# A change to a kernel

A Trainium2 kernel in raw Bass. Each change is traced through the code before it is run; then its result is given, and at the end why.

## The inputs

From the reference program:

~~~python
D_MODEL = 1024
BATCH = 1
SEQ = 256
DEPTH = 1
DEC_BATCH = 1
DEC_SEQ = 2048
PAST_LEN = 256
GRID_W = 64
CONV_DIM = 512
CONV_WIDTH = 31
N_HEADS = 8
QK_NOPE = 64
QK_ROPE = 32
V_DIM = 64
Q_LORA = 256
KV_LORA = 128
N_EXPERTS = 16
EXPERT_FF = 512
EC_FACTOR = 2
ROPE_BASE = 10000.0
Q_BLOCK = 128
EPS = 1e-6
IN_SIZES = (2 * CONV_DIM, Q_LORA, KV_LORA, QK_ROPE, 2 * D_MODEL)
IN_COLS = sum(IN_SIZES)
IN_SPLITS = tuple(int(s) for s in np.cumsum(IN_SIZES)[:-1])
kernel_name = 'hybrid_conformer_mla_ec_moe_diffusion_step'
~~~

The reference program's inputs, by name, type and shape:

~~~text
x_prompt: float32 [1, 256, 1024]
x_sample: float32 [1, 2048, 1024]
cache_ckv: float32 [1, 1, 256, 128]
cache_kpe: float32 [1, 1, 256, 32]
c: float32 [1, 1024]
c_ctx: float32 [1024]
w_ada: float32 [1, 1024, 6144]
b_ada: float32 [1, 6144]
norm1: float32 [1, 1024]
w_in: float32 [1, 1024, 3488]
conv_dw: float32 [1, 31, 512]
conv_dw_b: float32 [1, 512]
conv_ln_g: float32 [1, 512]
conv_ln_b: float32 [1, 512]
w_conv_out: float32 [1, 512, 1024]
q_norm: float32 [1, 256]
w_qb: float32 [1, 256, 768]
kv_norm: float32 [1, 128]
w_kvb: float32 [1, 128, 1024]
w_o_mla: float32 [1, 512, 1024]
w_out: float32 [1, 1024, 1024]
norm2: float32 [1, 1024]
w_router: float32 [1, 1024, 16]
w_e_gate: float32 [1, 16, 1024, 512]
w_e_up: float32 [1, 16, 1024, 512]
w_e_down: float32 [1, 16, 512, 1024]
final_norm: float32 [1024]
~~~

## The kernel

This version passes the check below. Parts that the changes do not touch are left out, as marked.

~~~python
from contextlib import ExitStack
import numpy as np
import concourse.bass as bass
from concourse import mybir
F32 = mybir.dt.float32
F32R = mybir.dt.float32r
BF16 = mybir.dt.bfloat16
U32 = mybir.dt.uint32
ACT = mybir.ActivationFunctionType
ALU = mybir.AluOpType
AX = mybir.AxisListType
P = 128
D = 1024
KD = D // P
S = 2048
PR = 256
T = S + PR
PAST = 256
KEYS = PAST + T
BLK = 512
# ... lines 21 to 27 left out
NOPE, ROPE, DV = 64, 32, 64
HQ = NOPE + ROPE
QL, KVL = 256, 128
E = 16
FF = 512
CAP = 2 * S // E
CAPP = 2 * PR // E
LIST = 64
# ... lines 36 to 51 left out
class Scope:
    def __init__(self, nc, ctx, tag):
        self.nc, self.ctx, self.tag, self.numbers = nc, ctx, tag, []
        ctx.callback(self.zero_sems)
    def sb(self, name, shape, dt=F32):
        return self.ctx.enter_context(self.nc.sbuf_tensor(f"{self.tag}_{name}", shape, dt))
    def ps(self, name, shape):
        return self.ctx.enter_context(self.nc.psum_tensor(f"{self.tag}_{name}", shape, F32))
    def sem(self, name):
        sem = self.ctx.enter_context(self.nc.semaphore(f"{self.tag}_{name}"))
        self.numbers.append(sem.num)
        return sem
# ... lines 64 to 77 left out
def front_phase(nc, t, hT_hi, hT_lo, w_first, ident, silu, kept):
    AU = 16
    NBL = len(BLOCKS)
    PAIRS = T // P // 2
# ... lines 82 to 87 left out
    OUT = FRONT_OUT + [(j, b) for j in range(2, J) if KINDS[j] in "mg" for b in range(NBL)]
# ... lines 89 to 92 left out
    PO = 3
    with ExitStack() as ctx:
# ... lines 95 to 113 left out
        po = p.ps("po", [P, PO, BLK])
# ... lines 115 to 118 left out
        x_ld = [kept.enter_context(nc.semaphore(f"fr_x_ld{k}")) for k in range(4)]
# ... lines 120 to 124 left out
        zero_done, half_a, half_d, turned = (p.sem(n) for n in ("zero_done", "half_a", "half_d", "turned"))
# ... lines 126 to 201 left out
                def squares(q):
                    for u in range(2):
                        i = 2 * q + u
                        act.wait_ge(x_ld[i % 4], 16 * (i // 4) + 16)
                        wait(act, sq_done, i)
                        act.activation(junk, x[:, i % 4], ACT.Square, accum_out=sumsq[:, q % 2, u:u + 1]).then_inc(sq_done, 1)
                    act.wait_ge(ms_done, q + 1)
                    act.activation(root[:, q % 2], meansq[:, q % 2], ACT.Sqrt).then_inc(root_done, 1)
# ... lines 210 to 483 left out
def latents_phase(nc, t, V, ident, raw, room, other, wc_hi, wc_lo):
    NBL = len(BLOCKS)
    RING, PO, SA, SD = 2, 5, 4, 2
    TILES = [n // P for _, n in BLOCKS]
    OUT = []
# ... lines 489 to 510 left out
        sq, diag = p.sb("sq", [P, 3, BLK]), p.sb("diag", [P, 2, BLK])
        turned = p.sb("turned", [P, 2, BLK])
# ... lines 513 to 515 left out
        ones = raw[:, KEYS + T - P:KEYS + T]
# ... lines 517 to 520 left out
        po = p.ps("po", [P, PO, BLK])
# ... lines 522 to 596 left out
                def squares(b):
                    n = BLOCKS[b][1]
                    act.wait_ge(lat_ld[b % RING], 16 * (b // RING) + 16)
                    wait(act, csum_done, b)
                    act.activation(sq[:, :, 0:n], lat[:, b % RING, :, 0:n], ACT.Square).then_inc(sq_done, 1)
# ... lines 602 to 807 left out
def attention_phase(nc, t, V, ident, raw, c_ld, room, other, wc_hi, wc_lo, wo_hi, wo_lo, banks, mixed, norm, eps,
# ... lines 809 to 815 left out
    NW = 4
# ... lines 817 to 857 left out
    with ExitStack() as ctx:
# ... lines 859 to 863 left out
        wraw = p.sb("wraw", [P, D])
        sums, inverse = p.sb("sums", [P, T // P]), p.sb("inverse", [P, T // P])
# ... lines 866 to 868 left out
        part = p.sb("part", [P, 2, 2, BLK])
        ones = p.sb("ones", [P, DV])
# ... lines 871 to 888 left out
        w_ld, w_hi_done, w_lo_done = p.sem("w_ld"), p.sem("w_hi_done"), p.sem("w_lo_done")
# ... lines 890 to 911 left out
        with nc.Block() as block:
# ... lines 913 to 1204 left out
            def _(dve):
# ... lines 1206 to 1223 left out
                    dve.tensor_scalar(q_hi[j // BH % 2][HQ:HQ + 1, tok:tok + n], bank_of(("turn", j))[0:1, 0:n], -1.0, None, ALU.mult
                                      ).then_inc(row_done, 1)
# ... lines 1226 to 1269 left out
                def normed():
# ... lines 1271 to 1323 left out
def mix_phase(nc, t, raw, c_ld, m_ld, wc_hi, wc_lo, wo_hi, wo_lo, w1_hi, w1_lo, banks, mixed, norm, eps,
# ... lines 1325 to 1328 left out
    with ExitStack() as ctx:
# ... lines 1330 to 1346 left out
        mm_done, gated, mix_done = (p.sem(n) for n in ("mm_done", "gated", "mix_done"))
# ... lines 1348 to 1363 left out
        with nc.Block() as block:
# ... lines 1365 to 1461 left out
            def _(act):
# ... lines 1463 to 1468 left out
                def squares(b):
                    n = BLOCKS[b][1]
                    wait(act, var_mm, b - 1)
                    for k in range(CT):
                        act.wait_ge(cent_done, CT * (b - 1) + k + 1)
                        act.activation(sq[:, k, 0:n], c[:, b % 2, k, 0:n], ACT.Square).then_inc(sq_done, 1)
# ... lines 1475 to 1502 left out
            def _(dve):
                def take(i):
# ... lines 1505 to 1536 left out
                def normed(b):
                    n = BLOCKS[b][1]
                    dve.wait_ge(rstd_done, b)
                    dve.wait_ge(sq_done, CT * b)
                    for k in range(CT):
                        dve.scalar_tensor_tensor(out=c[:, b % 2, k, 0:n], in0=c[:, b % 2, k, 0:n], scalar=norm[:, 0, k:k + 1],
                                                 in1=rstd[:, 0:n], op0=ALU.mult, op1=ALU.mult).then_inc(y_done, 1)
# ... lines 1544 to 1591 left out
def out_phase(nc, t, tab, pos, ident, raw, m_ld, w1_hi, w1_lo, gu_ld):
    PAIRS = T // P // 2
    LAST = PAIRS - 1
    QUARTERS, LISTS = 4, P // E
    ROUNDS = 15
    with ExitStack() as ctx:
        p = Scope(nc, ctx, "op")
        affT = p.sb("affT", [E, T])
        wraw = p.sb("wraw", [P, 2, D])
# ... lines 1601 to 1615 left out
        po = p.ps("po", [P, 2, D])
# ... lines 1617 to 1624 left out
        x_ld, x2_st, h_st = p.sems("x_ld", 2), p.sems("x2_st", 2), p.sems("h_st", 2)
        w_hi_done, w_lo_done = p.sem("w_hi_done"), p.sems("w_lo_done", 2)
# ... lines 1627 to 1629 left out
        gain_done, mm_done, gated, x2_done = (p.sem(n) for n in ("gain_done", "mm_done", "gated", "x2_done"))
        sq_done, ms_done, root_done, rstd_done = (p.sem(n) for n in ("sq_done", "ms_done", "root_done", "rstd_done"))
        scaled, h_done, tp_done, hT_done = (p.sem(n) for n in ("scaled", "h_done", "tp_done", "hT_done"))
        quarters_done, lps_done = p.sem("quarters_done"), p.sem("lps_done")
        lg_done, top_done, ex_done, einv_done = (p.sem(n) for n in ("lg_done", "top_done", "ex_done", "einv_done"))
        aff_done, at_done, affT_done = (p.sem(n) for n in ("aff_done", "at_done", "affT_done"))
        k = Scope(nc, ctx, "tk")
        aff4, left = k.sb("aff4", [P, QUARTERS, LIST]), k.sb("left", [P, LIST])
        val, rank = k.sb("val", [P, QUARTERS, LIST]), k.sb("rank", [P, QUARTERS, LIST], U32)
        listed = k.sb("listed", [P, QUARTERS, LIST, 2])
        over = k.sb("over", [P, QUARTERS, LIST])
        topp, atp, atpf = k.sb("topp", [E, CAPP]), k.sb("atp", [E, CAPP], U32), k.sb("atpf", [E, CAPP])
        quarter, four = k.sb("quarter", [E, 4, CAPP]), k.sb("four", [E, 4, CAPP])
        cand, low, kept = k.sb("cand", [P, 3], U32), k.sb("low", [P, 3], U32), k.sb("kept", [P, 1], U32)
# ... lines 1644 to 1667 stand in the diff
            k.sem(n) for n in ("atp_done", "turned", "tab_done", "tail", "sums_done", "listed_done", "list_st"))
        def pipeline(eng, step, loop=True):
            step(0, 0, False, False)
            step(0, 1, True, False)
# ... lines 1672 to 1681 left out
        with nc.Block() as block:
            @block.sync
            def _(sp):
# ... lines 1685 to 1701 left out
                for s in range(2):
                    for dst, at_col in ((shift, 3), (gain, 4)):
                        sp.dma_start(dst[:, s], t["mod"][s, at_col * D:(at_col + 1) * D].partition_broadcast(P)
# ... lines 1705 to 1707 left out
                sp.dma_start(unit[:], t["router_unit"]).then_inc(wr_ld, 16)
# ... lines 1709 to 1733 stand in the diff
                        sp.dma_start(t["h2"][bass.ds(j * P, P), :], h[:, u]).then_inc(h_st[u], 16)
                pipeline(sp, step, loop=False)
                step(LAST // 2, 0, True, True)
                for q in range(2):
                    sp.wait_ge(m_lo_done, PAIRS - 2 + q)
                    sp.dma_start(raw[:, q * 2 * D:(q + 1) * 2 * D].rearrange("p (g k n) -> p g k n", g=2, k=KD),
                                 t["w_gate_up"][q]).then_inc(gu_ld[q], 16)
                sp.wait_ge(listed_done, QUARTERS + 1)
                for q in range(QUARTERS):
                    sp.dma_start(t["ranked"].rearrange("(q p n) c -> q p n c", q=QUARTERS, p=P)[q], listed[:, q]).then_inc(list_st, 16)
                sp.wait_ge(list_st, 16 * QUARTERS)
                for u in range(2):
                    sp.wait_ge(x2_st[u], 16 * PAIRS)
                    sp.wait_ge(h_st[u], 16 * PAIRS)
            @block.scalar
            def _(act):
                def split_m(i, slot, half):
                    act.wait_ge(m_ld[slot], 16 * half + 16)
                    wait(act, mm_done, 2 * i - 2)
                    act.activation(m_hi[:, slot], m_raw[slot], ACT.Copy).then_inc(m_hi_done, 1)
                act.wait_ge(m_ld[0], 16)
                for ks in HALVES:
                    act.activation(m_hi[:, 0, ks], m_raw[0][:, ks], ACT.Copy).then_inc(first_hi, 1)
                for k in range(KD - W1):
                    act.wait_ge(w_ld[k], 16)
                    act.activation(w2_hi[:, k], raw_at[k], ACT.Copy).then_inc(w_hi_done, 1)
# ... lines 1760 to 1766 stand in the diff
                def copy_h(j, i, u):
                    act.wait_ge(tp_done, j + 1)
                    wait(act, quarters_done, i)
                    act.activation(hT[:, u], tp[:].rearrange("p (k n) -> p k n", k=KD), ACT.Copy).then_inc(hT_done, 1)
                def squares(j, i, u):
                    act.wait_ge(x2_done, j + 1)
                    wait(act, tp_done, j - 1)
                    wait(act, h_st[u], 16 * i)
                    act.activation(h[:, u], y[:, u], ACT.Square, accum_out=sumsq[:, u:u + 1]).then_inc(sq_done, 1)
                    act.wait_ge(ms_done, j + 1)
                    act.activation(root[:, u:u + 1], meansq[:, u:u + 1], ACT.Sqrt).then_inc(root_done, 1)
# ... lines 1778 to 1782 left out
                def copy_aff(i):
                    act.wait_ge(at_done, i + 1)
                    act.activation(affT[:, bass.ds(i * 2 * P, 2 * P)], at[:].rearrange("e u n -> e (u n)"), ACT.Copy
                                   ).then_inc(affT_done, 1)
                def step(c, slot, prev, old):
                    i = 2 * c + slot
                    if old:
                        copy_quarters(i - 2)
# ... lines 1791 to 1815 stand in the diff
                copy_aff(LAST)
                act.wait_ge(max_done, QUARTERS * LIST // 8)
                act.activation(listed[:, :, :, 1], val[:], ACT.Copy).then_inc(listed_done, 1)
            @block.gpsimd
            def _(pool):
                for k in range(0, KD - W1, 2):
                    pool.wait_ge(w_hi_done, k + 1)
                    pool.tensor_tensor(w2_lo[:, k], raw_at[k], w2_hi[:, k].bitcast(F32), ALU.subtract).then_inc(w_lo_done[0], 1)
                pool.wait_ge(rows_ld, 16 * 7)
                def shifted(j, u, s):
                    pool.wait_ge(scaled, j + 1)
                    pool.tensor_tensor(h[:, u], h[:, u], shift[:, s], ALU.add).then_inc(h_done, 1)
                def step(c, slot, prev, old):
# ... lines 1829 to 1840 stand in the diff
                def split_m(i, slot):
                    dve.wait_ge(m_hi_done, i)
                    dve.tensor_tensor(m_lo[:, slot], m_raw[slot], m_hi[:, slot].bitcast(F32), ALU.subtract
                                      ).then_inc(m_lo_done, 1)
                for half, ks in enumerate(HALVES):
                    dve.wait_ge(first_hi, half + 1)
                    dve.tensor_tensor(m_lo[:, 0, ks], m_raw[0][:, ks], m_hi[:, 0, ks].bitcast(F32), ALU.subtract).then_inc(first_lo, 1)
                for k in range(1, KD - W1, 2):
                    dve.wait_ge(w_hi_done, k + 1)
                    dve.tensor_tensor(w2_lo[:, k], raw_at[k], w2_hi[:, k].bitcast(F32), ALU.subtract).then_inc(w_lo_done[1], 1)
# ... lines 1851 to 1856 left out
                def gated_sum(j, i, u, s):
                    dve.wait_ge(mm_done, j + 1)
                    wait(dve, x2_st[u], 16 * i)
                    dve.tensor_tensor(y[:, u], po[:, u], gate[:, s], ALU.mult).then_inc(gated, 1)
                    dve.wait_ge(gated, j + 1)
                    dve.wait_ge(x_ld[u], 16 * i + 16)
                    dve.tensor_tensor(y[:, u], y[:, u], x[:, u], ALU.add).then_inc(x2_done, 1)
                def normed(j, u, s):
                    dve.wait_ge(sq_done, j + 1)
                    dve.tensor_scalar(meansq[:, u:u + 1], sumsq[:, u:u + 1], 1.0 / D, EPS, ALU.mult, ALU.add).then_inc(ms_done, 1)
                    dve.wait_ge(root_done, j + 1)
                    dve.reciprocal(rstd[:, u:u + 1], root[:, u:u + 1]).then_inc(rstd_done, 1)
                    dve.wait_ge(rstd_done, j + 1)
                    dve.scalar_tensor_tensor(out=h[:, u], in0=y[:, u], scalar=rstd[:, u:u + 1], in1=gain[:, s],
                                             op0=ALU.mult, op1=ALU.mult).then_inc(scaled, 1)
                def largest(i):
                    dve.wait_ge(lg_done, i + 1)
                    dve.tensor_reduce(top[:], lg, AX.X, ALU.max, negate=True).then_inc(top_done, 1)
                def affinities(i):
                    dve.wait_ge(ex_done, 2 * i + 2)
                    wait(dve, aff_done, 2 * i)
                    dve.reciprocal(einv[:], esum[:]).then_inc(einv_done, 1)
                    dve.wait_ge(einv_done, i + 1)
                    wait(dve, at_done, i)
                    for v in range(2):
                        dve.tensor_scalar(aff[:, v], ex[:, v], einv[:, v:v + 1], None, ALU.mult).then_inc(aff_done, 1)
# ... lines 1883 to 1892 left out
                def sort_round(q, r):
                    if r == 0 and q < QUARTERS - 1:
                        dve.wait_ge(aff_ld[q], 16 * LISTS)
                    rank_round(r, left[:] if r else aff4[:, q], left[:], val[:, q], rank[:, q])
                def step(c, slot, prev, old):
# ... lines 1898 to 1907 left out
                    if i >= 5 and i % 2 == 1:
                        for r in range(half, 2 * half):
                            sort_round(i // 2 - 2, r)
                    gated_sum(2 * i + 1, i, 1, 0)
                    normed(2 * i + 1, 1, 0)
                    if i >= 4 and i % 2 == 0:
                        for r in range(half):
                            sort_round(i // 2 - 2, r)
# ... lines 1916 to 1934 stand in the diff
                    rank_round(r, affT[:, S:T], affT[:, S:T], topp, atp)
                def prompt_lists():
                    dve.wait_ge(at_sorted, sorts[0])
                    dve.tensor_scalar(atpf[:], atp[:], 1.0, float(S), ALU.mult, ALU.add).then_inc(atp_done, 1)
                    dve.wait_ge(max_done, sorts[0])
                    for g in range(4):
                        dve.tensor_scalar(quarter[:, g], atp[:], 4.0, float(4 * S + g), ALU.mult, ALU.add).then_inc(atp_done, 1)
                        dve.tensor_copy(four[:, g], topp[:]).then_inc(atp_done, 1)
                def token_numbers():
                    dve.wait_ge(at_sorted, QUARTERS * LIST // 8)
                    for q in range(QUARTERS):
                        dve.tensor_scalar(listed[:, q, :, 0].bitcast(U32), rank[:, q], group0[:, q:q + 1], None, ALU.add
# ... lines 1947 to 1962 stand in the diff
                    wait(dve, total_done, r)
                    for c in range(3):
# ... lines 1965 to 1986 stand in the diff
                    wait(dve, low_done, r + 1)
                    dve.tensor_scalar(kept[:], digit[:], float(4 ** (ROUNDS - 1 - r)), None, ALU.mult).then_inc(kept_done, 1)
                    dve.wait_ge(kept_done, r + 1)
                    if r + 1 < ROUNDS:
# ... lines 1991 to 1994 left out
                dve.wait_ge(low_done, ROUNDS + 1)
                steps_done = [0]
                def tail_step(*args, op=None, **kw):
                    if steps_done[0]:
# ... lines 1999 to 2038 stand in the diff
                    wait(pe, gated, j - 1)
                    if not isinstance(i, int) or i > 0:
                        pe.wait_ge(m_lo_done, i)
                    for k in range(KD):
                        if isinstance(i, int) and i == 0 and u == 0 and k % 4 == 0:
                            pe.wait_ge(first_lo, k // 4 + 1)
                        if isinstance(i, int) and i == 0 and u == 0 and k >= W1:
                            pe.wait_ge(w_lo_done[(k - W1) % 2], (k - W1) // 2 + 1)
# ... lines 2047 to 2056 left out
                def router(i):
# ... lines 2058 to 2066 left out
                def logits(i):
                    pe.wait_ge(lps_done, i + 1)
                    for v in range(2):
                        mm = pe.matmul(lg[:, v], lps[:, v * P:(v + 1) * P], unit[:], start=True, stop=True, skip_group_check=True)
                    mm.then_inc(lg_done, 1)
                def turn(j, u):
                    pe.wait_ge(h_done, j + 1)
                    wait(pe, hT_done, j)
                    for k in range(KD):
                        mm = pe.transpose(tp[:, k * P:(k + 1) * P], h[:, u, k * P:(k + 1) * P], ident[:])
                    mm.then_inc(tp_done, 1)
                def turn_aff(i):
                    pe.wait_ge(aff_done, 2 * i + 2)
                    wait(pe, affT_done, i)
                    for v in range(2):
                        mm = pe.transpose(at[:, v], aff[:, v], ident[:])
                    mm.then_inc(at_done, 1)
                def step(c, slot, prev, old):
# ... lines 2085 to 2088 left out
                    if prev:
                        turn(2 * i - 2, 0)
                    if old:
                        logits(i - 2)
                    dense(2 * i + 1, i, slot, 1)
                    if prev:
# ... lines 2095 to 2143 stand in the diff
    ORDER = [*range(SAMPLE, TILES), *range(SAMPLE)]
    TOK = CAP + CAPP
    QD = D // 4
    M = FF // P
    SL = ((0, P), (P, P), (CAP, CAPP))
    with ExitStack() as ctx:
# ... lines 2150 to 2163 left out
        py, y3 = p.ps("py", [P, 2, D]), p.ps("y3", [P, QD])
# ... lines 2165 to 2170 left out
        pick_done, pick_s_done, xg_ld, y_st = p.sem("pick_done"), p.sem("pick_s_done"), p.sems("xg_ld", 3), p.sems("y_st", 3)
        tp_done, xhi_done, xlo_done = p.sem("tp_done"), p.sem("xhi_done"), p.sem("xlo_done")
# ... lines 2173 to 2179 stand in the diff
        xq = p.sb("xq", [P, QD])
        sum_l, mean_l, root_l, rstd_l = (p.sb(n, [P, 3]) for n in ("sum_l", "mean_l", "root_l", "rstd_l"))
# ... lines 2182 to 2203 left out
        with nc.Block() as block:
# ... lines 2205 to 2239 left out
            def _(pool):
                def gather(e, u):
                    pool.wait_ge(pick_done, e + 1)
                    pool.sem_inc(may_issue, 1)
                    for i, (_, n) in enumerate(SL):
                        pool.indirect_dma_start(xg[0:n, i], None, t["h2"], bass.IndirectOffsetOnAxis(ap=idx_g[0:n, u, i:i + 1], axis=0)
                                                ).then_inc(xg_ld[i], 16)
# ... lines 2247 to 2266 left out
                def gather_rows():
# ... lines 2268 to 2271 left out
                    pool.sem_inc(may_issue, 1)
                    for i in range(2):
                        pool.indirect_dma_start(xg[:, i], None, t["x2"], bass.IndirectOffsetOnAxis(ap=idx_s[:, 1, i:i + 1], axis=0)
                                                ).then_inc(row_ld[i], 16)
# ... lines 2276 to 2283 stand in the diff
                look_up(3)
                def expert(e, u, first, last):
                    for m in range(M):
                        if m == 0 and not last:
                            pool.wait_ge(tp_done, 6 * e + 6)
                            gather(e + 1, 1 - u)
# ... lines 2290 to 2315 left out
            def _(act):
# ... lines 2317 to 2325 left out
                def squares(n):
                    u = n % U
                    act.wait_ge(fx_ld[u], 16 * (n // U) + 16)
                    wait(act, sq_done, n - 1)
                    wait(act, rstd_done, n - U + 1)
                    act.activation(fsq[:, n % 2], fx[:, u], ACT.Square, accum_out=sumsq[:, u:u + 1]).then_inc(sq_done, 1)
                    act.wait_ge(ms_done, n + 1)
                    act.activation(root[:, u:u + 1], meansq[:, u:u + 1], ACT.Sqrt).then_inc(root_done, 1)
# ... lines 2334 to 2373 left out
            def _(dve):
# ... lines 2375 to 2387 left out
                def x_lo_part(e, i, half, u):
                    at0, n = SL[i]
                    dve.wait_ge(xhi_done, 6 * e + 2 * i + half + 1)
                    part = (slice(None), u, slice(4 * half, 4 * half + 4), slice(at0, at0 + n))
# ... lines 2392 to 2403 left out
                def normed(n):
# ... lines 2405 to 2409 left out
                    dve.reciprocal(rstd[:, u:u + 1], root[:, u:u + 1]).then_inc(rstd_done, 1)
                    dve.wait_ge(rstd_done, n + 1)
# ... lines 2412 to 2417 stand in the diff
                    for half in range(2):
                        x_lo_part(0, i, half, 0)
                def expert(e, u, first, last):
                    for m in range(M):
                        q, slot = M * e + m, m % 2
                        if m == 0 and not last:
# ... lines 2424 to 2475 left out
            def _(pe):
                def turn(e, i, half, u):
                    n = SL[i][1]
                    for k in range(4):
                        at0 = (4 * half + k) * P
                        mm = pe.transpose(turned_in(e, i, half)[:, k * n:(k + 1) * n], xg[0:n, i, at0:at0 + P], ident[0:n, 0:n])
                    mm.then_inc(tp_done, 1)
# ... lines 2483 to 2547 left out
def program(nc, t, upto=99):
    with ExitStack() as ctx:
        ident = ctx.enter_context(nc.sbuf_tensor("identity", [P, P], F32))
        silu = ctx.enter_context(nc.sbuf_tensor("silu", [P, KD, 2], F32))
        tab = ctx.enter_context(nc.sbuf_tensor("tab", [P, E, 4, 2], F32))
        pos = ctx.enter_context(nc.sbuf_tensor("pos", [P, 2, E], U32))
# ... lines 2554 to 2560 left out
        raw = ctx.enter_context(nc.sbuf_tensor("raw", [P, KEYS + T], F32))
        gu_ld = [ctx.enter_context(nc.semaphore(f"gu_ld{k}")) for k in range(2)]
        with ExitStack() as hold:
# ... lines 2564 to 2566 left out
            with ExitStack() as split:
                room = split.enter_context(nc.sbuf_tensor("room", [P, 2 * T + 2 * KEYS], F32R))
# ... lines 2569 to 2571 left out
                V = split.enter_context(nc.sbuf_tensor("V", [P, H, KEYS // P, DV], F32))
                old = V[:].rearrange("p h k d -> p (h k d)")
# ... lines 2574 to 2599 left out
def rotary_constants():
# ... lines 2601 to 2607 left out
    partner = np.where(first, d + half // 2, d - half // 2)
    sign = np.where(first, -1.0, 1.0).astype(np.float32)[:, None]
    return np.tile(np.cos(angle), (4, 1)), np.tile(np.sin(angle) * sign, (4, 1)), partner
def ranking_constants():
# ... lines 2612 to 2623 stand in the diff
    w_ada = i["w_ada"][0].reshape(KD, P, ADA)
# ... lines 2625 to 2636 left out
    for four in range(2):
# ... lines 2638 to 2643 left out
    a = {
# ... lines 2645 to 2653 left out
        "router_unit": np.tile(np.eye(2 * E, E, dtype=np.float32), (4, 1)),
# ... lines 2655 to 2689 left out
~~~

## The check

Each version is built for the chip and then run in the instruction-level simulator with its race detector on. The run must end, and the outputs must be finite and agree with the reference within bounds. A version can fail by a data race, a semaphore race, a deadlock, NaN or inf, wrong values, a read of memory that it has not written, or a refusal by the build. The simulator fills memory that was never written with NaN and refuses most reads of bytes that still belong to an earlier tile.

## Change 1, to the kernel above

~~~diff
--- before.py
+++ after.py
@@ -1644,24 +1644,23 @@
         digit, reach = k.sb("digit", [P, 1]), k.sb("reach", [P, 3])
         bits = k.sb("bits", [P, ROUNDS, 3], U32)
         same, before, ones = k.sb("same", [P, P]), k.sb("before", [P, P]), k.sb("ones", [P, P])
-        same_b = wraw[:, 0, 0:P // 2].bitcast(BF16)
+        same_b, before_b, ones_b = (wraw[:, 0, n * P // 2:(n + 1) * P // 2].bitcast(BF16) for n in range(3))
+        lists = wraw[:, 1, 0:QUARTERS * P]
         group0, slot_of, base = k.sb("group0", [P, QUARTERS]), k.sb("slot", [P, 2]), k.sb("base", [P, 2, E])
-        count, room = k.sb("count", [P, 3], BF16), k.sb("room", [P, 1])
-        n_gt, n_ge, n_eq, cum_eq, take, cum, off = (k.sb(n, [P, QUARTERS]) for n in (
-            "n_gt", "n_ge", "n_eq", "cum_eq", "take", "cum", "off"))
-        diag = x[:, 0, 0:QUARTERS * P].rearrange("p (q n) -> p q n", q=QUARTERS)
+        count = k.sb("count", [P, 3], BF16)
+        n_gt, n_ge, n_eq, take = (k.sb(n, [P, QUARTERS], BF16) for n in ("n_gt", "n_ge", "n_eq", "take"))
+        spare = k.sb("spare", [P, QUARTERS])
         over3 = x[:, 0, 0:3 * QUARTERS * LIST].rearrange("p (c n) -> p c n", c=3)
-        starts = x[:, 0, QUARTERS * P:2 * QUARTERS * P].rearrange("p (e g) -> p e g", e=E)
-        reached, begins = (y[:, u].rearrange("p (i e g) -> p i e g", i=2, e=E) for u in range(2))
-        groups, begun = k.sb("groups", [P, 2, E]), k.sb("begun", [P, 2, E])
+        diag = x[:, 0, 3 * QUARTERS * LIST:].bitcast(BF16).rearrange("p (q n) -> p q n", q=QUARTERS)
+        begins = y[:, 0].rearrange("p (i e g) -> p i e g", i=2, e=E)
+        begun = k.sb("begun", [P, 2, E])
         sums = po[:, 0, 0:E]
-        total, sum_gt = sums[:, 0:3], sums[:, 3:4]
-        eq_before, off_sum = sums[:, 4:4 + QUARTERS], sums[:, 8:8 + QUARTERS]
+        total, ahead, off_sum = sums[:, 0:3], sums[:, 4:4 + QUARTERS], sums[:, 8:8 + QUARTERS]
         tbank = tp[:, 0:3 * E].rearrange("p (v e) -> p v e", v=3)
-        offs = po[:, 0, BLK:BLK + QUARTERS * P]
+        offs, places = po[:, 0, BLK:BLK + QUARTERS * P], x[:, 0, 0:QUARTERS * P]
         aff_ld, aff_pool_ld, const_ld = k.sems("aff_ld", QUARTERS), k.sem("aff_pool_ld"), k.sem("const_ld")
         same_done, max_done, at_sorted, cut_done = k.sem("same_done"), k.sem("max_done"), k.sem("at_sorted"), k.sem("cut_done")
-        digit_done = k.sem("digit_done")
+        digit_done, lists_ld = k.sem("digit_done"), k.sem("lists_ld")
         count_done, total_done, kept_done, low_done, cand_done = (
             k.sem(n) for n in ("count_done", "total_done", "kept_done", "low_done", "cand_done"))
         atp_done, turned, tab_done, tail, sums_done, listed_done, list_st = (
@@ -1709,25 +1708,34 @@
                 for dst, src in ((bits, "rank_bits"), (same, "rank_same"), (before, "rank_before"), (group0, "rank_group0"),
                                  (slot_of, "rank_slot"), (base, "rank_base"), (ones, "rank_ones")):
                     sp.dma_start(dst[:], t[src]).then_inc(const_ld, 16)
-                def load_quarter(q, lists):
+                sp.wait_ge(w_lo_done[1], 1)
+                sp.dma_start(lists, t["rank_lists"]).then_inc(lists_ld, 16)
+                def load_quarter(q, groups):
                     sp.wait_ge(affT_done, 2 * q + 2)
-                    for g in lists:
+                    load_lists(q, groups)
+                def load_lists(q, groups):
+                    for g in groups:
                         at0 = (LISTS * q + g) * LIST
                         sp.dma_start(aff4[g * E:(g + 1) * E, q], affT[:, at0:at0 + LIST]).then_inc(aff_ld[q], 16)
                 def step(c, slot, prev, old):
                     i = 2 * c + slot
                     if i + 2 < PAIRS:
                         load_m(i + 2, slot)
-                    if i >= 4 and i % 2 == 0:
+                    if i in (4, 6):
                         load_quarter(i // 2 - 2, range(LISTS))
+                    if i == LAST:
+                        sp.wait_ge(affT_done, LAST - 1)
+                        load_lists(QUARTERS - 1, range(LISTS // 2))
+                        sp.wait_ge(affT_done, LAST)
+                        load_lists(QUARTERS - 1, range(LISTS // 2, LISTS, 2))
                     for u in range(2):
                         j = 2 * i + u
-                        if i == LAST and u == 1:
-                            load_quarter(QUARTERS - 1, range(0, LISTS, 2))
                         sp.wait_ge(x2_done, j + 1)
                         sp.dma_start(t["x2"][bass.ds(j * P, P), :], y[:, u]).then_inc(x2_st[u], 16)
                         if i + 1 < PAIRS:
                             load_x(i + 1, u)
+                    if i == LAST - 1:
+                        load_quarter(QUARTERS - 2, range(LISTS))
                     for u in range(2):
                         j = 2 * i + u
                         sp.wait_ge(h_done, j + 1)
@@ -1760,7 +1768,8 @@
                 split_m(1, 1, 0)
                 act.wait_ge(const_ld, 16 * 7)
                 act.wait_ge(w_lo_done[0], 1)
-                act.activation(same_b, same[:], ACT.Copy).then_inc(same_done, 1)
+                for dst, src in ((same_b, same[:]), (before_b, before[:]), (ones_b, ones[:])):
+                    act.activation(dst, src, ACT.Copy).then_inc(same_done, 1)
                 def copy_quarters(i):
                     act.wait_ge(quarters_done, i + 1)
                     act.activation(lps[:], quarters, ACT.Copy).then_inc(lps_done, 1)
@@ -1791,25 +1800,25 @@
                     for u in range(2):
                         if prev:
                             copy_h(2 * i - 2 + u, i - 1, u)
+                        if old and u == 1:
+                            copy_aff(i - 2)
                         squares(2 * i + u, i, u)
                         if old and u == 0:
                             exponentials(i - 2)
                         if u == 0 and prev:
                             split_m(i + 1, 1 - slot, c + slot)
-                    if old:
-                        copy_aff(i - 2)
                 pipeline(act, step)
                 copy_quarters(LAST - 2)
                 copy_h(2 * LAST - 2, LAST - 1, 0)
-                squares(2 * LAST, LAST, 0)
                 exponentials(LAST - 2)
                 copy_h(2 * LAST - 1, LAST - 1, 1)
                 copy_aff(LAST - 2)
                 copy_quarters(LAST - 1)
                 exponentials(LAST - 1)
                 copy_aff(LAST - 1)
+                squares(2 * LAST, LAST, 0)
+                copy_h(2 * LAST, LAST, 0)
                 squares(2 * LAST + 1, LAST, 1)
-                copy_h(2 * LAST, LAST, 0)
                 copy_h(2 * LAST + 1, LAST, 1)
                 copy_quarters(LAST)
                 exponentials(LAST)
@@ -1829,12 +1838,12 @@
                     for u in range(2):
                         shifted(2 * (2 * c + slot) + u, u, 0)
                 pipeline(pool, step)
-                shifted(2 * LAST, 0, 1)
                 pool.wait_ge(affT_done, LAST)
                 q = QUARTERS - 1
-                for g in range(1, LISTS, 2):
+                for g in range(LISTS // 2 + 1, LISTS, 2):
                     at0 = (LISTS * q + g) * LIST
                     pool.dma_start(aff4[g * E:(g + 1) * E, q], affT[:, at0:at0 + LIST]).then_inc(aff_pool_ld, 16)
+                shifted(2 * LAST, 0, 1)
                 shifted(2 * LAST + 1, 1, 1)
             @block.vector
             def _(dve):
@@ -1916,19 +1925,22 @@
                 pipeline(dve, step, loop=False)
                 dve.memset(tab[:], 0.0).then_inc(tab_done, 1)
                 dve.memset(low[:].bitcast(F32), 0.0).then_inc(low_done, 1)
-                dve.memset(cum_eq[:], 0.0).then_inc(tab_done, 1)
-                dve.memset(cum[:], 0.0).then_inc(tab_done, 1)
-                gated_sum(2 * LAST, LAST, 0, 1)
-                largest(LAST - 2)
-                normed(2 * LAST, 0, 1)
-                affinities(LAST - 2)
                 dve.wait_ge(const_ld, 16 * 7)
                 dve.tensor_copy(cand[:], bits[:, 0]).then_inc(cand_done, 1)
                 for r in range(2):
                     sort_round(QUARTERS - 2, r)
+                largest(LAST - 2)
+                for r in range(2, 4):
+                    sort_round(QUARTERS - 2, r)
+                affinities(LAST - 2)
+                for r in range(4, 6):
+                    sort_round(QUARTERS - 2, r)
                 largest(LAST - 1)
                 affinities(LAST - 1)
-                gated_sum(2 * LAST + 1, LAST, 1, 1)
+                gated_sum(2 * LAST, LAST, 0, 1)
+                for r in range(6, LIST // 8):
+                    sort_round(QUARTERS - 2, r)
+                normed(2 * LAST, 0, 1)
                 def prompt_round(r):
                     if r == 0:
                         dve.wait_ge(affT_done, PAIRS)
@@ -1947,16 +1959,21 @@
                                           ).then_inc(listed_done, 1)
                 def tab_prompt():
                     dve.wait_ge(turned, 1)
-                    dve.wait_ge(tab_done, 3)
+                    dve.wait_ge(tab_done, 1)
                     dve.tensor_copy(tab[0:CAPP, :, 2, 0].bitcast(U32), tbank[0:CAPP, 0]).then_inc(tab_done, 1)
                     dve.tensor_copy(tab[:, :, 2, 1], tbank[:, 1]).then_inc(tab_done, 1)
                     dve.tensor_copy(tab[:, :, 3, 0].bitcast(U32), tbank[:, 2]).then_inc(tab_done, 1)
-                left_over = [lambda r=r: sort_round(QUARTERS - 2, r) for r in range(2, LIST // 8)]
-                left_over += [lambda r=r: sort_round(QUARTERS - 1, r) for r in range(LIST // 8)]
-                left_over.append(token_numbers)
-                prompt = {7: (0,), 8: (1, 2), 9: (3,)}
-                dve.wait_ge(aff_ld[QUARTERS - 1], 8 * LISTS)
-                dve.wait_ge(aff_pool_ld, 8 * LISTS)
+                beside = {r: [lambda n=n: sort_round(QUARTERS - 1, n) for n in ns]
+                          for r, ns in {0: (0, 1), 1: (2,), 4: (3, 4), 5: (5,), 6: (6,), 7: (7,)}.items()}
+                beside[2] = [lambda: gated_sum(2 * LAST + 1, LAST, 1, 1)]
+                beside[3] = [lambda: normed(2 * LAST + 1, 1, 1)]
+                beside[7].insert(0, lambda: largest(LAST))
+                beside[8] = [lambda: affinities(LAST), token_numbers]
+                for n in range(CAPP // 8):
+                    beside[10 + n] = [lambda n=n: prompt_round(n)]
+                beside[14] = [prompt_lists]
+                dve.wait_ge(aff_ld[QUARTERS - 1], 16 * (LISTS - LISTS // 4))
+                dve.wait_ge(aff_pool_ld, 16 * (LISTS // 4))
                 dve.wait_ge(x2_done, 2 * LAST + 1)
                 for r in range(ROUNDS):
                     dve.wait_ge(cand_done, r + 1)
@@ -1965,22 +1982,8 @@
                         dve.tensor_scalar(over3[:, c], aff4[:].rearrange("p q n -> p (q n)"),
                                           cand[:, c:c + 1].bitcast(F32), None, ALU.is_ge, ALU.add, accum_out=count[:, c:c + 1]
                                           ).then_inc(count_done, 1)
-                    if r == 0:
-                        normed(2 * LAST + 1, 1, 1)
-                    if r == 4:
-                        largest(LAST)
-                    if r == 5:
-                        affinities(LAST)
-                    for n in prompt.get(r, ()):
-                        prompt_round(n)
-                    if r == 10:
-                        prompt_lists()
-                    if r == 13:
-                        tab_prompt()
-                    if r not in prompt:
-                        for work in left_over[0:2]:
-                            work()
-                        del left_over[0:2]
+                    for work in beside.get(r, ()):
+                        work()
                     dve.wait_ge(total_done, r + 1)
                     dve.tensor_scalar(reach[:], total, float(CAP), None, ALU.is_ge, ALU.add, accum_out=digit[:]).then_inc(digit_done, 1)
                     dve.wait_ge(digit_done, r + 1)
@@ -1999,40 +2002,30 @@
                         dve.wait_ge(tail, steps_done[0])
                     op(*args, **kw).then_inc(tail, 1)
                     steps_done[0] += 1
-                def cumulate(dst, src):
-                    tail_step(dst[:, 1:2], src[:, 0:1], op=dve.tensor_copy)
-                    for q in range(2, QUARTERS):
-                        tail_step(dst[:, q:q + 1], dst[:, q - 1:q], src[:, q - 1:q], ALU.add, op=dve.tensor_tensor)
                 dve.wait_ge(count_done, 3 * ROUNDS)
                 for n, compare in ((n_gt, ALU.is_gt), (n_ge, ALU.is_ge)):
                     tail_step(over[:], aff4[:], low[:, 0:1].bitcast(F32), None, compare, op=dve.tensor_scalar)
-                    tail_step(n[:], over[:], AX.X, ALU.add, op=dve.tensor_reduce)
+                    with nc.allow_low_precision(reason="whole numbers up to 64 are exact in bfloat16"):
+                        tail_step(n[:], over[:], AX.X, ALU.add, op=dve.tensor_reduce)
                 tail_step(n_eq[:], n_ge[:], n_gt[:], ALU.subtract, op=dve.tensor_tensor)
-                cumulate(cum_eq, n_eq)
+                tab_prompt()
                 dve.wait_ge(sums_done, 1)
-                tail_step(room[:], sum_gt, -1.0, float(CAP), ALU.mult, ALU.add, op=dve.tensor_scalar)
-                tail_step(take[:], eq_before, -1.0, room[:], ALU.mult, ALU.add, op=dve.tensor_scalar)
-                tail_step(out=take[:], in0=take[:], scalar=0.0, in1=n_eq[:], op0=ALU.max, op1=ALU.min, op=dve.scalar_tensor_tensor)
-                tail_step(take[:], take[:], n_gt[:], ALU.add, op=dve.tensor_tensor)
-                cumulate(cum, take)
+                tail_step(spare[:], ahead, -1.0, float(CAP), ALU.mult, ALU.add, op=dve.tensor_scalar)
+                tail_step(out=spare[:], in0=spare[:], scalar=0.0, in1=n_eq[:], op0=ALU.max, op1=ALU.min, op=dve.scalar_tensor_tensor)
+                tail_step(take[:], spare[:], n_gt[:], ALU.add, op=dve.tensor_tensor)
                 dve.wait_ge(sums_done, 2)
-                tail_step(off[:], off_sum, op=dve.tensor_copy)
-                dve.wait_ge(x2_done, 2 * PAIRS)
-                for q in range(QUARTERS):
-                    tail_step(diag[:, q], ident[:], off[:, q:q + 1], None, ALU.mult, op=dve.tensor_scalar)
+                tail_step(diag, ident[:].unsqueeze(1).to_broadcast([P, QUARTERS, P]),
+                          off_sum.unsqueeze(2).to_broadcast([P, QUARTERS, P]), ALU.mult, op=dve.tensor_tensor)
                 dve.wait_ge(sums_done, 3)
-                for u in range(2):
-                    dve.wait_ge(x2_st[u], 16 * PAIRS)
-                tail_step(starts, offs.rearrange("p (g e) -> p e g", e=E), op=dve.tensor_copy)
+                dve.wait_ge(lists_ld, 16)
+                tail_step(places, lists, offs, ALU.add, op=dve.tensor_tensor)
+                dve.wait_ge(x2_st[0], 16 * PAIRS)
                 for i in range(2):
-                    tail_step(reached[:, i], starts, slot_of[:, i:i + 1], None, ALU.is_le, op=dve.tensor_scalar)
-                    tail_step(out=begins[:, i], in0=starts, scalar=slot_of[:, i:i + 1], in1=starts, op0=ALU.is_le, op1=ALU.mult,
+                    tail_step(out=begins[:, i], in0=offs.rearrange("p (g e) -> p e g", e=E), scalar=slot_of[:, i:i + 1],
+                              in1=places.rearrange("p (g e) -> p e g", e=E), op0=ALU.is_ge, op1=ALU.mult,
                               op=dve.scalar_tensor_tensor)
-                tail_step(groups[:], reached, AX.X, ALU.add, op=dve.tensor_reduce)
                 tail_step(begun[:], begins, AX.X, ALU.max, op=dve.tensor_reduce)
-                tail_step(out=groups[:], in0=groups[:], scalar=float(E * LIST), in1=base[:], op0=ALU.mult, op1=ALU.add,
-                          op=dve.scalar_tensor_tensor)
-                tail_step(pos[:], groups[:], begun[:], ALU.subtract, op=dve.tensor_tensor)
+                tail_step(pos[:], begun[:], base[:], ALU.add, op=dve.tensor_tensor)
             @block.tensor
             def _(pe):
                 def dense(j, i, slot, u, between=()):
@@ -2095,49 +2088,57 @@
                         turn(2 * i - 1, 1)
                     if old:
                         turn_aff(i - 2)
-                pipeline(pe, step)
-                dense(2 * LAST, LAST, 0, 0)
-                router(LAST - 2)
-                turn(2 * LAST - 2, 0)
-                logits(LAST - 2)
-                dense(2 * LAST + 1, LAST, 0, 1,
-                      ((1, lambda: turn(2 * LAST - 1, 1)), (3, lambda: turn_aff(LAST - 2)), (4, lambda: router(LAST - 1)),
-                       (6, lambda: logits(LAST - 1))))
-                turn_aff(LAST - 1)
-                turn(2 * LAST, 0)
-                pe.wait_ge(same_done, 1)
-                pe.wait_ge(gated, 2 * LAST + 1)
-                for r in range(ROUNDS):
-                    if r == 2:
-                        turn(2 * LAST + 1, 1)
-                    if r == 3:
-                        router(LAST)
-                    if r == 4:
-                        logits(LAST)
-                    if r == 6:
-                        turn_aff(LAST)
-                    if r == 12:
-                        pe.wait_ge(hT_done, 2 * PAIRS)
-                        pe.wait_ge(atp_done, 9)
-                        pe.transpose(tbank[0:CAPP, 0], atpf[:], ident[0:E, 0:E])
-                        pe.transpose(tbank[:, 1], four[:].rearrange("e g n -> e (g n)"), ident[0:E, 0:E])
-                        pe.transpose(tbank[:, 2], quarter[:].rearrange("e g n -> e (g n)"), ident[0:E, 0:E]).then_inc(turned, 1)
+                def turn_tables():
+                    pe.wait_ge(hT_done, 2 * PAIRS)
+                    pe.wait_ge(atp_done, 9)
+                    pe.transpose(tbank[0:CAPP, 0], atpf[:], ident[0:E, 0:E])
+                    pe.transpose(tbank[:, 1], four[:].rearrange("e g n -> e (g n)"), ident[0:E, 0:E])
+                    pe.transpose(tbank[:, 2], quarter[:].rearrange("e g n -> e (g n)"), ident[0:E, 0:E]).then_inc(turned, 1)
+                def totals(r):
                     pe.wait_ge(count_done, 3 * r + 3)
                     wait(pe, digit_done, r)
                     pe.matmul(total, same_b, count[:], start=True, stop=True, skip_group_check=True).then_inc(total_done, 1)
+                def running(out, part, last):
+                    mm = pe.matmul(out, before_b, part[:], start=True, stop=False, skip_group_check=True)
+                    for d in range(1, QUARTERS):
+                        mm = pe.matmul(out[:, d:], same_b, part[:, 0:QUARTERS - d], start=False, stop=last and d == QUARTERS - 1,
+                                       skip_group_check=True)
+                    return mm
+                pipeline(pe, step)
+                dense(2 * LAST, LAST, 0, 0,
+                      ((1, lambda: router(LAST - 2)), (2, lambda: turn(2 * LAST - 2, 0)), (3, lambda: logits(LAST - 2)),
+                       (4, lambda: turn(2 * LAST - 1, 1)), (5, lambda: turn_aff(LAST - 2)), (5, lambda: router(LAST - 1)),
+                       (6, lambda: logits(LAST - 1))))
+                pe.wait_ge(same_done, 3)
+                def first_total():
+                    pe.wait_ge(gated, 2 * LAST + 1)
+                    totals(0)
+                dense(2 * LAST + 1, LAST, 0, 1, ((0, lambda: turn_aff(LAST - 1)), (5, first_total)))
+                for r in range(1, ROUNDS):
+                    if r == 2:
+                        turn(2 * LAST, 0)
+                    if r == 5:
+                        turn(2 * LAST + 1, 1)
+                    if r == 6:
+                        router(LAST)
+                    if r == 7:
+                        logits(LAST)
+                    if r == 9:
+                        turn_aff(LAST)
+                    totals(r)
                 pe.wait_ge(digit_done, ROUNDS)
-                pe.wait_ge(tab_done, 3)
+                turn_tables()
+                pe.wait_ge(gated, 2 * PAIRS)
+                pe.wait_ge(tail, 5)
+                running(ahead, n_eq, False)
+                for q in range(QUARTERS):
+                    mm = pe.matmul(ahead, same_b, n_gt[:, q:q + 1].to_broadcast([P, QUARTERS]), start=False,
+                                   stop=(q == QUARTERS - 1), skip_group_check=True)
+                mm.then_inc(sums_done, 1)
                 pe.wait_ge(tail, 8)
-                for q in range(QUARTERS):
-                    pe.matmul(sum_gt, same[:], n_gt[:, q:q + 1], start=(q == 0), stop=(q == QUARTERS - 1), skip_group_check=True)
-                pe.matmul(eq_before, before[:], n_eq[:], start=True, stop=False, skip_group_check=True)
-                pe.matmul(eq_before, same[:], cum_eq[:], start=False, stop=True, skip_group_check=True).then_inc(sums_done, 1)
-                pe.wait_ge(tail, 15)
-                pe.matmul(off_sum, before[:], take[:], start=True, stop=False, skip_group_check=True)
-                pe.matmul(off_sum, same[:], cum[:], start=False, stop=True, skip_group_check=True).then_inc(sums_done, 1)
-                pe.wait_ge(tail, 20)
-                pe.wait_ge(gated, 2 * PAIRS)
-                pe.matmul(offs, ones[:], diag.rearrange("p q n -> p (q n)"), start=True, stop=True).then_inc(sums_done, 1)
+                running(off_sum, take, True).then_inc(sums_done, 1)
+                pe.wait_ge(tail, 9)
+                pe.matmul(offs, ones_b, diag.rearrange("p q n -> p (q n)"), start=True, stop=True).then_inc(sums_done, 1)
 def moe_phase(nc, t, tab, pos, ident, raw, gu_ld):
     U, SAMPLE, TILES = 9, S // P, T // P
     BEFORE, LATE, LATER = 4, 9, 13
@@ -2173,7 +2174,7 @@
         g_mm, u_mm, d_mm = p.sem("g_mm"), p.sem("u_mm"), p.sem("d_mm")
         silu_done, hid_done, hhi_done, hlo_done, y_done = (
             p.sem(n) for n in ("silu_done", "hid_done", "hhi_done", "hlo_done", "y_done"))
-        may_issue = p.sem("may_issue")
+        may_issue, looked = p.sem("may_issue"), p.sem("looked")
         fx, fsq = p.sb("fx", [P, U, D]), p.sb("fsq", [P, 2, D])
         norm, norm3, qsame = p.sb("norm", [P, D]), p.sb("norm3", [P, QD]), p.sb("qsame", [P, P])
         sumsq, meansq, root, rstd = (p.sb(n, [P, U]) for n in ("sumsq", "meansq", "root", "rstd"))
@@ -2276,8 +2277,9 @@
                     pool.indirect_dma_start(xq[:], None, t["x2"].rearrange("t (g n) -> (t g) n", g=4),
                                             bass.IndirectOffsetOnAxis(ap=idx_s[:, 1, 3:4], axis=0)).then_inc(row_ld[2], 16)
                 look_up(0)
+                pool.sem_inc(looked, 1)
+                gather(0, 0)
                 look_up(1)
-                gather(0, 0)
                 pool.wait_ge(glo_done, 1)
                 split_gu(1, 1)
                 look_up(2)
@@ -2412,6 +2414,7 @@
                     dve.scalar_tensor_tensor(out=fx[:, u], in0=fx[:, u], scalar=rstd[:, u:u + 1], in1=norm[:],
                                              op0=ALU.mult, op1=ALU.mult).then_inc(f_done, 1)
                 dve.wait_ge(ghi_done, 1)
+                dve.wait_ge(looked, 1)
                 dve.tensor_tensor(gu_lo[:, 0], raw_gu[:, 0], gu_hi[:, 0].bitcast(F32), ALU.subtract).then_inc(glo_done, 1)
                 pick(0, 0)
                 for i in range(3):
@@ -2612,12 +2615,13 @@
     group, expert = np.divmod(np.arange(P), E)
     same = expert[:, None] == expert[None, :]
     slot = np.arange(P)[:, None] + np.array([0, P])[None, :]
-    base = slot[:, :, None] + LIST * np.arange(E)[None, None, :] - E * LIST
+    base = slot[:, :, None] + LIST * np.arange(E)[None, None, :]
+    lists = np.tile(np.repeat(np.arange(S // LIST) * E * LIST, E), (P, 1))
     f = np.float32
     return {"rank_bits": np.tile((np.arange(1, 4)[None, :] << np.arange(28, -1, -2)[:, None]).astype(np.uint32), (P, 1, 1)),
             "rank_same": same.astype(f), "rank_before": (same & (group[:, None] < group[None, :])).astype(f),
-            "rank_group0": (group[:, None] * LIST + np.arange(0, S, P // E * LIST)[None, :]).astype(f), "rank_slot": slot.astype(f),
-            "rank_base": base.astype(f), "rank_ones": np.ones((P, P), f),
+            "rank_group0": (group[:, None] * LIST + np.arange(0, S, P // E * LIST)[None, :]).astype(f), "rank_slot": -slot.astype(f),
+            "rank_base": base.astype(f), "rank_ones": -np.ones((P, P), f), "rank_lists": lists.astype(f),
             "quarter_same": (np.arange(P)[:, None] % CAPP == np.arange(P)[None, :] % CAPP).astype(f)}
 def laid_out(i):
     w_in = i["w_in"][0].reshape(KD, P, -1)
~~~

### Trace

**Step 1. The diff, hunk by hunk.**
- Tiles (1644): `before_b`, `ones_b` join `same_b` in `wraw[:, 0]`. `lists` is `wraw[:, 1, 0:512]`; `n_gt, n_ge, n_eq, take` become BF16; `diag` is BF16 in `x[:, 0, 768:]`; `ahead` is po columns 4:8; `places` is `x[:, 0, 0:512]`; `lists_ld` is new.
- sync: load of `rank_lists`; quarter loads move to i = 4, 6, 7, 8.
- scalar: three copies on `same_done`; `copy_aff(i-2)` before the second `squares`; tail reordered.
- gpsimd: lists 5 and 7 loaded, ahead of `shifted(16)`.
- vector: tail reordered, `beside` table, shorter ranking end.
- tensor: `between` entries, `totals`, `running`, new wait counts.
- moe: `looked`, and `gather(0, 0)` before `look_up(1)`.
- Constants: `rank_slot` and `rank_ones` negated, `rank_base` shifted, `rank_lists` added.

**Step 2. The aliases in wraw.** The slices n·128//2 give fp32 columns 0:64, 64:128, 128:192, each 128 bf16 wide. The scalar writes follow `act.wait_ge(w_lo_done[0], 1)`, as for `same_b`; the tensor queue waits `same_done, 3`, one per copy. Row 1 is written by DMA after `sp.wait_ge(w_lo_done[1], 1)`, the vector subtraction of k = 1, which itself waited `w_hi_done` 2, so the scalar read of k = 1 is ordered too. The definition of `raw_at` is left out; that k = 1 is the last user of row 1 is not printed. `places` reads after `lists_ld, 16`.

**Step 3. Quarter loads.** One `affT_done` covers 256 columns. Quarter 2 is pairs 4 and 5: count 6, from `copy_aff(5)`, asked for in sync step 7. Quarter 3: lists 0–3 are columns 1536–1791, pair 6, count 7; lists 4 and 6 need count 8, and lists 5 and 7 on gpsimd wait `affT_done, LAST` = 8. Increments: 6·16 = 96 on `aff_ld[3]` against 16·(8−2); 32 on `aff_pool_ld` against 16·2. Both match, and all eight lists are covered once.

**Step 4. Does moving `copy_aff` make a cycle in the loop?** `squares(2i+1)` now follows `copy_aff(i-2)`, which needs `turn_aff(i-2)`, which needs `affinities(i-2)`. Vector `normed(2i+1)` needs those squares. The printed end of the vector step holds only sorts, `gated_sum` and `normed`, so `affinities` sits in the omitted lines before them. `turn_aff` follows `dense(2i+1)`, which asks for `gated` 2i, and `turn(2i-1)`, whose copy precedes `copy_aff`. No cycle.

**Step 5. Tail before round 0.** Tensor, inside dense 16: router 6, turn 14, logits 6, turn 15, turn_aff 6, router 7, logits 7. Scalar: copy_quarters 6, copy_h 14, exponentials 6, copy_h 15, copy_aff 6, copy_quarters 7, exponentials 7, copy_aff 7. Vector: sorts, largest 6, affinities 6, largest 7, affinities 7, gated_sum 16. Each wait points to an earlier item: logits 6 to copy_quarters 6, exponentials 6 to largest 6, turn_aff 6 to affinities 6, logits 7 to copy_quarters 7. Two `between` entries share index 5; how `dense` walks them is in the omitted lines. A walk that kept one per key would drop a call; nothing printed says so.

In dense 17, `turn_aff(7)` at 0 frees copy_aff 7, hence squares 16, hence vector `normed(16)`, then counts of round 0, then `first_total` at index 5. Sync step 8 waits count 8 before the last stores, and count 8 needs none of them.

**Step 6. Is `total` written while bank 0 is still read?** po holds two banks per half. `first_total` waits `gated` 17, the read of `po[:, 0]`; dense 17 fills banks 2 and 3. `totals(r)` waits `digit_done` r, after the vector read. Disjoint or ordered.

**Step 7. Rounds 1 to 14.** Round 2: turn 16, needing `h_done` 17, from normed 16. Vector `beside[2]` has gated_sum 17 (dense 17 has ended before totals 1); `beside[3]` has normed 17, whose squares follow copy_h 16, fed by turn 16 before totals 2. Turn 17 at 5, router 8 at 6, logits 8 at 7 before totals 7; largest 8 in `beside[7]`; affinities 8 in `beside[8]`; turn_aff 8 at 9; prompt rounds 10–13 (CAPP//8 = 4) wait count 9; `prompt_lists` at 14 makes 1+8 = 9 for `atp_done`. Quarter 3 sorts: 2+1+2+1+1+1 = 8, all issued before `token_numbers`, so 32 sorts precede it.

**Step 8. Tail counts.** over, n_gt, over, n_ge, n_eq give 5 = `pe.wait_ge(tail, 5)`. spare, spare, take give 8. diag gives 9. `tab_prompt` uses `tab_done` 1, the only remaining memset; its `turned` comes from `turn_tables`, issued before the tensor queue waits for tail 5 and fed by round 14. It reads the tp banks while sums go to po.

**Step 9. The PSUM accumulation.** `running(ahead, n_eq, False)`: the start matmul writes all of columns 4:8, so every bit there is set; d = 1, 2, 3 add `same` times `part[:, 0:4-d]` to `out[:, d:]`. Column q gets before·n_eq[q] plus same·n_eq of earlier quarters. Four broadcast matmuls add the greater counts. The Trainium skill's PSUM page warns that a second `first_mm` clears the bits of the whole bank. `off_sum` starts only after tail 8, when `ahead` has been closed and read; clearing leaves data alone. Good.

**Step 10. Precision and operands.** List counts are at most 64, offsets at most CAP = 256: exact in bf16. The bf16 reductions sit under `allow_low_precision`. Products run bf16 with bf16. Vector instructions take one PSUM tensor each: `off_sum` with `ident`, `offs` with `lists`, `offs` with `places`; the second-PSUM-input fault named on the same page is avoided.

**Step 11. The formula.** offs at column (4 quarters × 8 groups = G)·16+e is −off. `lists` is 1024·G, so places = 1024·G − off. The mask −off ≥ −slot is off ≤ slot. Since off grows by at most 64 per list, places rises with G and the maximum picks the last list begun. Adding slot + 64e gives 1024·G + 64e + slot − off, equal to the old count·1024 + (slot + 64e − 1024) − begun. For G = 0 the value is 0, matching masked zeros.

**Step 12. Overlaid bytes.** `diag` and `places` lie in `x[:, 0]`, read last by gated_sum 16 and guarded by `x2_done` 17; over3 writes end at `count_done` 45. `begins` fills `y[:, 0]`: the store is closed by `x2_st[0]` 144, squares 16 by `sq_done` in normed 16. `y[:, 1]` is no longer written, so its dropped wait is harmless.

**Step 13. moe.** The vector queue waits `looked` before the first `glo_done`; gpsimd raises it after `look_up(0)`, ahead of its own `glo_done` wait. `gather(0, 0)` waits `pick_done` 1. Whether pick 0 reads only what `look_up(0)` fetched is in omitted lines; the printed order fits a first-group lookup.

**Step 14. Weighing.** No printed line gives a fault. The riskiest new access is the DMA into `wraw[:, 1]`, closed by `sp.wait_ge(w_lo_done[1], 1)`. The remaining doubt is in unseen code: the duplicated index 5 and the lookup order. A pass is forecast.

Verdict before the run: it passes the check (chance of passing: 80 in 100).

### Result

The version passed the check. It also gave the right result on a Trainium2 chip.

## Why change 1 passed

A near version failed with a semaphore race:

~~~text
SemaphoreRace: Activation (I-21759) waits for semaphore $182 tk_const_ld >= 112, which can be met by SP (I-21579) (incremented it to 16), SP (I-21580) (incremented it to 32), SP (I-21581) (incremented it to 48), SP (I-21582) (incremented it to 64), SP (I-21583) (incremented it to 80), SP (I-21584) (incremented it to 96), SP (I-21585) (incremented it to 112) and also by SP (I-21580) (incremented it to 32), SP (I-21581) (incremented it to 48), SP (I-21582) (incremented it to 64), SP (I-21583) (incremented it to 80), SP (I-21584) (incremented it to 96), SP (I-21585) (incremented it to 112), SP (I-21587) (incremented it to 128): on hardware the wait may pass after either.
~~~

From that version to this one:

~~~diff
--- before.py
+++ after.py
@@ -1661,5 +1661,5 @@
         aff_ld, aff_pool_ld, const_ld = k.sems("aff_ld", QUARTERS), k.sem("aff_pool_ld"), k.sem("const_ld")
         same_done, max_done, at_sorted, cut_done = k.sem("same_done"), k.sem("max_done"), k.sem("at_sorted"), k.sem("cut_done")
-        digit_done = k.sem("digit_done")
+        digit_done, lists_ld = k.sem("digit_done"), k.sem("lists_ld")
         count_done, total_done, kept_done, low_done, cand_done = (
             k.sem(n) for n in ("count_done", "total_done", "kept_done", "low_done", "cand_done"))
@@ -1710,5 +1710,5 @@
                     sp.dma_start(dst[:], t[src]).then_inc(const_ld, 16)
                 sp.wait_ge(w_lo_done[1], 1)
-                sp.dma_start(lists, t["rank_lists"]).then_inc(const_ld, 16)
+                sp.dma_start(lists, t["rank_lists"]).then_inc(lists_ld, 16)
                 def load_quarter(q, groups):
                     sp.wait_ge(affT_done, 2 * q + 2)
@@ -1926,5 +1926,5 @@
                 dve.memset(tab[:], 0.0).then_inc(tab_done, 1)
                 dve.memset(low[:].bitcast(F32), 0.0).then_inc(low_done, 1)
-                dve.wait_ge(const_ld, 16 * 8)
+                dve.wait_ge(const_ld, 16 * 7)
                 dve.tensor_copy(cand[:], bits[:, 0]).then_inc(cand_done, 1)
                 for r in range(2):
@@ -2018,4 +2018,5 @@
                           off_sum.unsqueeze(2).to_broadcast([P, QUARTERS, P]), ALU.mult, op=dve.tensor_tensor)
                 dve.wait_ge(sums_done, 3)
+                dve.wait_ge(lists_ld, 16)
                 tail_step(places, lists, offs, ALU.add, op=dve.tensor_tensor)
                 dve.wait_ge(x2_st[0], 16 * PAIRS)
~~~

The easiest place to break was the late eighth constant load. `rank_lists` goes out after `sp.wait_ge(w_lo_done[1], 1)`, which orders it behind the early weight split but not behind the scalar queue's `act.wait_ge(const_ld, 16 * 7)`.

In the near version it incremented `const_ld` too. The message shows the Activation wait for 112 met either by SP I-21579 to I-21585, or by I-21580 to I-21585 with I-21587. The second set omits the first load. That Activation wait stands before the copies of `same`, `before` and `ones`. The message states the fault: on hardware the wait may pass after either set. The DMA skill page gives the hardware reason: a later DMA's early completions can fill the count while an earlier one is still landing.

Here `.then_inc(lists_ld, 16)` leaves exactly seven increments on `const_ld`, 7 × 16 = 112, so 112 means all seven landed. The vector queue's `const_ld` wait drops from `16 * 8` to `16 * 7`, and `dve.wait_ge(lists_ld, 16)` guards the only printed reader of `lists`, the `places` sum. The near version was not run on a chip as far as is shown; this version gave the right result there.

The trace in hindsight. The forecast was right. Recounts hold: 96 and 32 on the quarter-3 semaphores, 8 sorts per quarter and 32 in all, tail 5, 8 and 9, `atp_done` 9, and the position formula of step 11.

The pass rests on steps 3, 5, 7 and 8, which close the wait counts. Step 2 noted that `places` reads after `lists_ld, 16`, but never asked why `lists` needs its own semaphore; the risk on `const_ld` went unexamined.

Steps 2, 4, 5 and 13 leaned on left-out lines: `raw_at`, the place of `affinities`, how `dense` walks two entries at 5, and what `look_up(0)` fetches. The pass leaves no sign of a fault in any of them.

To carry over. When a change adds a later DMA to a group of loads, check whether any wait for the group's old total can still be pending when the new DMA issues; if that wait keeps the old total and nothing orders the new DMA after that wait or after the loads it counts, the new load needs its own semaphore and its reader its own wait.
